# A change to a kernel

A Trainium2 kernel in Tile for eight cores. Each change is traced through the code before it is run; then its result is given, and at the end why.

## The inputs

From the reference program:

~~~python
D_MODEL = 2048
BATCH = 1
SEQ = 256
DEPTH = 1
S5_WIDTH = D_MODEL // 4
S5_GROUP = 16
S5_GROUPS = S5_WIDTH // S5_GROUP
S5_STATE = 64
LRU_WIDTH = 3 * D_MODEL // 4
LRU_HEADS = 12
LRU_HEAD_DIM = LRU_WIDTH // LRU_HEADS
CONV_WIDTH = 4
LRU_C = 8.0
IN_COLS = S5_WIDTH + 2 * LRU_WIDTH + 2 * D_MODEL
MOE_GROUPS = 4
EXPERTS_PER_GROUP = 8
N_EXPERTS = MOE_GROUPS * EXPERTS_PER_GROUP
TOP_K = 2
EXPERT_FF = D_MODEL // 8
NORM_EPS = 1e-6
kernel_name = 'hybrid_s5_rglru_hmoe_block'
~~~

The reference program's inputs, by name, type and shape, before any split over the cores:

~~~text
x: bfloat16 [1, 256, 2048]
norm_mix_w: bfloat16 [1, 2048]
w_in: bfloat16 [1, 2048, 7680]
b_gate: bfloat16 [1, 4096]
s5_lam_re: bfloat16 [1, 32, 64]
s5_lam_im: bfloat16 [1, 32, 64]
s5_log_step: bfloat16 [1, 32]
s5_b_re: bfloat16 [1, 32, 64, 16]
s5_b_im: bfloat16 [1, 32, 64, 16]
s5_c_re: bfloat16 [1, 32, 16, 64]
s5_c_im: bfloat16 [1, 32, 16, 64]
s5_d: bfloat16 [1, 512]
s5_w_glu: bfloat16 [1, 512, 512]
s5_b_glu: bfloat16 [1, 512]
lru_conv_w: bfloat16 [1, 4, 1536]
lru_conv_b: bfloat16 [1, 1536]
lru_w_a: bfloat16 [1, 12, 128, 128]
lru_b_a: bfloat16 [1, 1536]
lru_w_x: bfloat16 [1, 12, 128, 128]
lru_b_x: bfloat16 [1, 1536]
lru_lambda: bfloat16 [1, 1536]
w_proj_s5: bfloat16 [1, 512, 2048]
w_proj_lru: bfloat16 [1, 1536, 2048]
w_out: bfloat16 [1, 2048, 2048]
norm_ffn_w: bfloat16 [1, 2048]
w_router_group: bfloat16 [1, 2048, 4]
b_router_group: bfloat16 [1, 4]
w_router_expert: bfloat16 [1, 2048, 32]
b_router_expert: bfloat16 [1, 32]
w_e_gate: bfloat16 [1, 32, 2048, 256]
w_e_up: bfloat16 [1, 32, 2048, 256]
w_e_down: bfloat16 [1, 32, 256, 2048]
norm_final_w: bfloat16 [2048]
~~~

## The kernel

This version passes the check below. Parts that the changes do not touch are left out, as marked.

~~~python
import math
import concourse.bass as bass
from concourse import mybir
BF = mybir.dt.bfloat16
F32 = mybir.dt.float32
ACT = mybir.ActivationFunctionType
ALU = mybir.AluOpType
AX = mybir.AxisListType
# ... lines 9 to 15 stand in the diff
def input_shard_spec():
    return {
        "s5_lam_re": (None, ALL8, None),
# ... lines 19 to 36 left out
def kernel(tc, ins, outs):
    nc = tc.nc
    V, S, P, T = nc.vector, nc.scalar, nc.gpsimd, nc.tensor
    pid = nc.sync.partition_id()
    vpid = nc.vector.partition_id()
    head0 = nc.sync.snap(pid + pid // 2)
    headu = nc.sync.snap(pid // 2 * 3 + pid % 2 * 2)
# ... lines 44 to 49 stand in the diff
        tc.sbuf_pool(name="wts", bufs=1) as wp,
        tc.sbuf_pool(name="cst", bufs=1) as cp,
        tc.sbuf_pool(name="act", bufs=1) as ap,
        tc.sbuf_pool(name="rot", bufs=1) as rp,
# ... lines 54 to 60 stand in the diff
            with tc.collective(replica_groups=RG, shared_outs=[dst], sems=1) as cc:
                (r,) = cc.sems
                n = cc.remote_dma_broadcast_einops(dst, src, remote_sem=r, repeat=pattern, sizes=sizes)
                cc.wait_inc(r, n, acquire=[dst])
        def after(dma, other, why):
            tc.add_manual_dep(dma.ins, other.ins.name, mybir.DependencyInfo(mybir.DependencyClass.Sync, mybir.DependencyReason.DATA), reason=why)
        warm = cp.tile([128, 4], F32, name="warm")
        V.memset(warm[:], 0.5)
        S.activation(out=warm[:, 1:2], in_=warm[:, 0:1], func=ACT.Exp)
        zz = cp.tile([128, 512], BF, name="zz")
        V.memset(zz[:], 0.0)
        pw = cp.tile([128, 2], F32, name="pw")
        V.memset(pw[:, 0:1], -0.5)
        V.memset(pw[:, 1:2], 0.5)
        idf = cp.tile([128, 128], F32, name="idf")
        P.memset(idf[:], 0.0)
        P.affine_select(out=idf[:], in_=idf[:], pattern=[[-1, 128]], compare_op=ALU.not_equal, fill=1.0, base=0, channel_multiplier=1)
        idb = cp.tile([128, 128], BF, name="idb")
        P.tensor_copy(out=idb[:], in_=idf[:])
        x_sb = ap.tile([128, 2, 2048], BF, tag="C", name="x_sb")
# ... lines 81 to 90 left out
        itt = ap.tile([128, 256], F32, tag="yt", name="itt")
# ... lines 92 to 103 left out
        nc.sync.dma_start(out=wx, in_=w_in[:, :, bass.ds(head0 * 128 + 512, 256)])
        wu = wp.tile([128, 16, 64], BF, name="wu")
        nc.sync.dma_start(out=wu[:], in_=w_in[:, :, bass.ds(pid * 64, 64)])
        wax = cp.tile([128, 2, 2, 128], BF, name="wax")
        for i, nm in enumerate(("lru_w_a", "lru_w_x")):
            nc.sync.dma_start(out=wax[:, i], in_=ins[nm][0, bass.ds(head0, 2)].rearrange("h i j -> i h j"))
        lcw = cp.tile([128, 2, 4], BF, name="lcw")
        for k in range(4):
            nc.sync.dma_start(out=lcw[:, :, k], in_=ins["lru_conv_w"][0, k, bass.ds(head0 * 128, 256)].rearrange("(h p) -> p h", p=128))
# ... lines 113 to 115 left out
        for i, hd in enumerate((headu, heads)):
            nc.sync.dma_start(out=wy[:, :, 128 * i : 128 * i + 128], in_=w_in[:, :, bass.ds(hd * 128 + 2048, 128)])
# ... lines 118 to 120 left out
        for i in range(2):
            nc.sync.dma_start(
                out=bg[:, i, :], in_=ins["b_gate"][0, bass.ds(pid * 256 + 2048 * i, 256)].rearrange("(m p) -> p m", p=128)
            )
        for i in range(2):
            nc.sync.dma_start(out=wgt[:, i], in_=w_in[:, :, bass.ds(pid * 256 + 3584 + 2048 * i, 256)])
        wps = wp.tile([128, 4, 256], BF, name="wps")
# ... lines 128 to 134 stand in the diff
        wr = cp.tile([128, 2, 36], BF, name="wr")
        nc.sync.dma_start(out=wr[:, :, 0:4], in_=ins["w_router_group"][0].rearrange("(m p) e -> p m e", p=128))
        nc.sync.dma_start(out=wr[:, :, 4:36], in_=ins["w_router_expert"][0].rearrange("(m p) e -> p m e", p=128))
        nfr = cp.tile([128, 2], BF, name="nfr")
        nc.sync.dma_start(out=nfr[:], in_=ins["norm_ffn_w"][0, bass.ds(pid * 256, 256)].rearrange("(m p) -> p m", p=128))
        nfb = cp.tile([128, 256], BF, name="nfb")
        nc.sync.dma_start(out=nfb[:], in_=ins["norm_ffn_w"][0:1, bass.ds(pid * 256, 256)].to_broadcast([128, 256]))
        brt = cp.tile([128, 36], BF, name="brt")
        nc.sync.dma_start(out=brt[:, 0:4], in_=ins["b_router_group"][0:1, :].to_broadcast([128, 4]))
        nc.sync.dma_start(out=brt[:, 4:36], in_=ins["b_router_expert"][0:1, :].to_broadcast([128, 32]))
        wf4 = cp.tile([4, 512], BF, name="wf4")
        nc.sync.dma_start(out=wf4[:], in_=ins["norm_final_w"].rearrange("(j c) -> j c", j=4))
        wg = wp.tile([128, 4, 2, 16, 256], BF, name="wg")
        wd = wp.tile([128, 4, 2, 2048], BF, tag="w32", name="wd")
        chunks = []
        for e in range(4):
            for i, nm in enumerate(("w_e_gate", "w_e_up")):
                chunks.append((wg[:, e, i], ins[nm][0, e].rearrange("(p k) f -> p k f", k=16)))
        for e in range(4):
            chunks.append((wd[:, e], ins["w_e_down"][0, e].rearrange("(f p) d -> p f d", p=128)))
# ... lines 155 to 167 left out
        for _ in range(6):
            T.matmul(wps0[:], lhsT=idb[:], rhs=zz[:], start=True, stop=True)
        ssq = cp.tile([128, 2], F32, name="ssq")
        junk = ap.tile([128, 2048], BF, tag="B", name="junk")
        S.activation(out=junk[:], in_=x_sb[:, 0, :], func=ACT.Square, accum_out=ssq[:, 0:1])
        prm = cp.tile([128, 24, 2], F32, name="prm")
        (LR, LI, STP, EM, TH, RR, AB, SN, CS, NR, NI, DEN, CR, CI, T1, T2) = (prm[:, i, :] for i in range(16))
        V.tensor_copy(out=prm[:, 0:2, :], in_=lam[:])
# ... lines 176 to 178 left out
        V.tensor_tensor(out=TH, in0=LI, in1=STP, op=ALU.mult)
        V.tensor_tensor(out=EM, in0=LR, in1=STP, op=ALU.mult)
        nwf = cp.tile([128, 16], F32, name="nwf")
        V.tensor_copy(out=nwf[:], in_=nw[:])
# ... lines 183 to 185 left out
        V.tensor_scalar(out=an1[:, 1], in0=TH, scalar1=1.0 / TWO_PI, scalar2=MAGIC, op0=ALU.mult, op1=ALU.add)
        V.tensor_scalar(out=an1[:, 1], in0=an1[:, 1], scalar1=MAGIC, scalar2=None, op0=ALU.subtract)
        V.scalar_tensor_tensor(out=an1[:, 0], in0=an1[:, 1], scalar=-TWO_PI, in1=TH, op0=ALU.mult, op1=ALU.add)
        V.tensor_scalar(out=an1[:, 0], in0=an1[:, 0], scalar1=math.pi, scalar2=-math.pi, op0=ALU.min, op1=ALU.max)
        V.scalar_tensor_tensor(out=an1[:, 1], in0=an1[:, 0], scalar=-1.0, in1=an1[:, 0], op0=ALU.mult, op1=ALU.max)
        ang = ap.tile([128, 2, 256], F32, tag="t5", name="ang")
# ... lines 192 to 194 left out
        P.tensor_scalar(out=nrd[:], in0=ang[:], scalar1=1.0 / TWO_PI, scalar2=MAGIC, op0=ALU.mult, op1=ALU.add)
        P.tensor_scalar(out=nrd[:], in0=nrd[:], scalar1=-MAGIC, scalar2=-TWO_PI, op0=ALU.add, op1=ALU.mult)
        P.tensor_tensor(out=ang[:], in0=nrd[:], in1=ang[:], op=ALU.add)
        sn = ap.tile([128, 2, 256], F32, tag="sn", name="sn")
        cs = ap.tile([128, 2, 256], F32, tag="cs", name="cs")
        xl = ap.tile([128, 2, 259], F32, tag="xl", name="xl")
        P.memset(xl[:, :, 0:3], 0.0)
        xh = ap.tile([128, 2, 16, 256], BF, tag="A", name="xh")
        xts = [ps([128, 4, 2, 128], BF) for _ in range(4)]
        for k4 in range(4):
# ... lines 205 to 283 left out
        dg = ap.tile([128, 2, 128], F32, tag="t7", name="dg")
# ... lines 285 to 301 left out
        V.tensor_copy(out=rbc[:].rearrange("p (a t) -> p t a", t=2), in_=rps[:])
# ... lines 303 to 305 left out
        V.tensor_scalar(out=ang[:], in0=ang[:], scalar1=math.pi, scalar2=-math.pi, op0=ALU.min, op1=ALU.max)
        V.scalar_tensor_tensor(out=nrd[:], in0=ang[:], scalar=-1.0, in1=ang[:], op0=ALU.mult, op1=ALU.max)
        S.activation(out=sn[:], in_=ang[:], func=ACT.Sin)
        S.activation(out=cs[:], in_=nrd[:], func=ACT.Sin, scale=-1.0, bias=hpi[:])
        S.activation(out=sp[:, 3], in_=sp[:, 2], func=ACT.Ln)
        S.activation(out=warm[:, 2:3], in_=warm[:, 0:1], func=ACT.Tanh)
        P.tensor_scalar(out=sp[:, 4], in0=sp[:, 2], scalar1=-1.0, scalar2=None, op0=ALU.add)
        V.tensor_scalar(out=sp[:, 5], in0=sp[:, 4], scalar1=0.0, scalar2=None, op0=ALU.is_equal)
        P.tensor_tensor(out=sp[:, 4], in0=sp[:, 4], in1=sp[:, 5], op=ALU.add)
        V.reciprocal(out=sp[:, 4], in_=sp[:, 4])
        P.tensor_tensor(out=sp[:, 3], in0=sp[:, 3], in1=sp[:, 4], op=ALU.mult)
        P.tensor_tensor(out=sp[:, 3], in0=sp[:, 3], in1=sp[:, 5], op=ALU.add)
        P.tensor_tensor(out=sp[:, 3], in0=sp[:, 3], in1=sp[:, 1], op=ALU.mult)
        V.tensor_scalar(out=sp[:, 6], in0=sp[:, 6], scalar1=0.0, scalar2=None, op0=ALU.max)
        P.tensor_tensor(out=sp[:, 3], in0=sp[:, 3], in1=sp[:, 6], op=ALU.add)
        n4sp = cp.tile([128, 2], F32, name="n4sp")
        P.tensor_scalar(out=n4sp[:], in0=sp[:, 3], scalar1=-4.0, scalar2=None, op0=ALU.mult)
        hbg = cp.tile([128, 2, 2], F32, name="hbg")
        P.tensor_scalar(out=hbg[:], in0=bg[:], scalar1=0.5, scalar2=None, op0=ALU.mult)
        lcf = cp.tile([128, 2, 4], F32, name="lcf")
        V.tensor_copy(out=lcf[:], in_=lcw[:])
        V.tensor_copy(out=lpf[:, 1:4], in_=lpar[:, 1:4])
        lhb = cp.tile([128, 2, 2], F32, name="lhb")
        P.tensor_scalar(out=lhb[:], in0=lpf[:, 1:3, :], scalar1=0.5, scalar2=None, op0=ALU.mult)
# ... lines 330 to 339 left out
        for i in range(2):
            T.transpose(cps[:, i, :], cdb[:, i].rearrange("q j p -> q (j p)"), idf[0:64, 0:64])
        hbp = ps([64, 1])
        T.matmul(hbp[:], lhsT=dp[:].rearrange("p a q -> p (a q)"), rhs=dgf[:, 1:2], start=True, stop=True)
        uts = ap.tile([128, 2, 64], F32, tag="y1", name="uts")
        S.activation(out=uts[:], in_=utp[:], func=ACT.Copy)
        ups = ps([64, 256])
# ... lines 347 to 349 left out
        onb = cp.tile([128, 128], BF, name="onb")
        P.memset(onb[:], 1.0)
        upb = cp.tile([128, 128], BF, name="upb")
        P.memset(upb[:], 1.0)
        P.affine_select(out=upb[:], in_=upb[:], pattern=[[1, 128]], compare_op=ALU.is_gt, fill=0.0, base=0, channel_multiplier=-1)
        grp = cp.tile([128, 128], F32, name="grp")
        P.tensor_copy(out=grp[:], in_=idf[:])
        for d in (-96, -64, -32, 32, 64, 96):
            P.affine_select(out=grp[:], in_=grp[:], pattern=[[-1, 128]], compare_op=ALU.not_equal, fill=1.0, base=d, channel_multiplier=1)
        jsel = cp.tile([4, 128], BF, name="jsel")
        P.memset(jsel[:], 1.0)
        P.affine_select(out=jsel[:], in_=jsel[:], pattern=[[1, 128]], compare_op=ALU.is_ge, fill=0.0, base=0, channel_multiplier=-32)
        P.affine_select(out=jsel[:], in_=jsel[:], pattern=[[-1, 128]], compare_op=ALU.is_ge, fill=0.0, base=31, channel_multiplier=32)
        ngb = cp.tile([128, 128], BF, name="ngb")
# ... lines 364 to 373 stand in the diff
                for h in range(2):
                    rhs = xh[:, h, k, :] if m == 0 else xh[:, h, k, bass.ds(todd * 128, 128)]
                    T.matmul(yps2[m][:], lhsT=wy[:, k, 128 * m : 128 * m + 128], rhs=rhs, start=(k == 0 and h == 0), stop=(k == 15 and h == 1))
        cv = ap.tile([128, 2, 256], F32, name="cv")
        cvh = ap.tile([128, 2, 2, 256], BF, tag="u1", name="cvh")
        u = ap.tile([64, 256], F32, name="u")
        def conv(m):
            V.tensor_scalar(out=cv[:, m], in0=xl[:, m, 0:256], scalar1=lcf[:, m, 0:1], scalar2=lpf[:, 3, m : m + 1], op0=ALU.mult, op1=ALU.add)
            for k in range(1, 4):
                V.scalar_tensor_tensor(out=cv[:, m], in0=xl[:, m, k : k + 256], scalar=lcf[:, m, k : k + 1], in1=cv[:, m], op0=ALU.mult, op1=ALU.add)
            S.activation(out=cvh[:, 0, m], in_=cv[:, m], func=ACT.Copy)
        ymm(0, 0, 4)
        for t in range(2):
            T.transpose(ups[:, 128 * t : 128 * t + 128], uts[:, t, :], idf[:])
        ymm(0, 4, 12)
        brp = ps([128, 2, 256])
        bip = ps([128, 2, 256])
        V.tensor_copy(out=bdT[:], in_=bps[:])
        V.tensor_copy(out=hbgl[:], in_=hbp[:])
        conv(0)
        V.tensor_tensor(out=u[:], in0=ups[:], in1=rbc[0:64, :], op=ALU.mult)
        V.tensor_tensor(out=cvh[:, 1, 0], in0=cv[:, 0], in1=cvh[:, 0, 0], op=ALU.subtract)
# ... lines 396 to 399 left out
        V.tensor_tensor(out=cvh[:, 1, 1], in0=cv[:, 1], in1=cvh[:, 0, 1], op=ALU.subtract)
# ... lines 401 to 408 left out
        thr = ap.tile([128, 2, 256], F32, tag="t5", name="thr")
        thi = ap.tile([128, 2, 256], F32, tag="t6", name="thi")
        la = ap.tile([128, 2, 256], F32, tag="u3", name="la")
        lq = ap.tile([128, 2, 256], F32, tag="u2", name="lq")
# ... lines 413 to 417 left out
        S.activation(out=thr[:], in_=la[:], func=ACT.Square)
        C_, S_ = cs[:], sn[:]
        mm4 = ap.tile([128, 4, 2, 256], F32, tag="TT", name="mm4")
        m1, m2, m3, m4 = (mm4[:, i] for i in range(4))
        V.tensor_tensor(out=m1, in0=brp[:], in1=C_, op=ALU.mult)
        V.tensor_tensor(out=m2, in0=bip[:], in1=S_, op=ALU.mult)
        P.tensor_tensor(out=m1, in0=m1, in1=m2, op=ALU.add)
        V.tensor_tensor(out=m3, in0=bip[:], in1=C_, op=ALU.mult)
        V.tensor_tensor(out=m4, in0=brp[:], in1=S_, op=ALU.mult)
        P.tensor_tensor(out=m3, in0=m3, in1=m4, op=ALU.subtract)
        zr = ap.tile([128, 2, 256], F32, tag="t7", name="zr")
# ... lines 429 to 435 left out
        S.activation(out=warm[:, 2:3], in_=warm[:, 0:1], func=ACT.Sqrt)
        V.scalar_tensor_tensor(out=lq[:], in0=thr[:], scalar=1.0, in1=lq[:], op0=ALU.add, op1=ALU.mult)
        S.activation(out=lq[:], in_=lq[:], func=ACT.Sqrt, scale=-1.0)
        S.activation(out=warm[:, 3:4], in_=warm[:, 0:1], func=ACT.Tanh)
        V.tensor_tensor(out=m1, in0=zr[:], in1=C_, op=ALU.mult)
        P.tensor_tensor(out=m2, in0=zi[:], in1=S_, op=ALU.mult)
        V.tensor_tensor(out=m3, in0=zr[:], in1=S_, op=ALU.mult)
        P.tensor_tensor(out=m4, in0=zi[:], in1=C_, op=ALU.mult)
# ... lines 444 to 453 left out
        V.scalar_tensor_tensor(out=thi[:], in0=thi[:], scalar=1.0, in1=cv[:], op0=ALU.add, op1=ALU.mult)
        V.tensor_tensor(out=m1, in0=m1, in1=m2, op=ALU.subtract)
        V.tensor_tensor(out=m3, in0=m3, in1=m4, op=ALU.add)
# ... lines 457 to 476 left out
        branch = tc.collective(replica_groups=RG, shared_outs=[ys[:], lall[0][:], lall[1][:], mall0[:]], sems=5)
        cc = branch.__enter__()
        def send(i, dst, src, pattern, sizes=None):
            n = cc.remote_dma_broadcast_einops(dst, src, remote_sem=cc.sems[i], repeat=pattern, sizes=sizes)
            cc.wait_inc(cc.sems[i], n, acquire=[dst])
# ... lines 482 to 490 left out
        yt = ap.tile([64, 256], F32, tag="yt", name="yt")
# ... lines 492 to 505 left out
        S.activation(out=yhl[:, 0, :], in_=y1[:], func=ACT.Copy)
        S.activation(out=ytm[:], in_=ytm[:], func=ACT.Tanh, scale=GK)
        V.tensor_tensor(out=yhl[:, 1, :], in0=y1[:], in1=yhl[:, 0, :], op=ALU.subtract)
        send(2, yall, yhl[:].rearrange("p h t -> p (h t)"), S5PAT, {"a": 4, "p": 16})
        V.scalar_tensor_tensor(out=yg[:], in0=ytm[:], scalar=1.0, in1=yv[:], op0=ALU.add, op1=ALU.mult)
        V.tensor_tensor(out=pk[:, 0:256], in0=cvf[:, bass.ds(odd * 256, 256)], in1=yg[:, 0:256], op=ALU.mult)
        V.tensor_tensor(out=pk[:, 256:384], in0=cvf[:, bass.ds(256 - odd * 128, 128)], in1=yg[:, 256:384], op=ALU.mult)
        S.activation(out=lhl[:, 0], in_=pk[:], func=ACT.Copy)
        V.tensor_tensor(out=lhl[:, 1], in0=pk[:], in1=lhl[:, 0], op=ALU.subtract)
        for h in range(2):
            send(h, lall[h][:], lhl[:, h], "R p f -> S p R f")
# ... lines 517 to 521 left out
        gps = ps([64, 256])
# ... lines 523 to 525 left out
                    gps[:], lhsT=wglp[:, a].rearrange("p b q -> p (b q)"), rhs=yall[:, a, 256 * h : 256 * h + 256],
                    start=(a == 0 and h == 0), stop=(a == 3 and h == 1),
                )
# ... lines 529 to 535 stand in the diff
        send(3, s5a, s5o[:].rearrange("p h t -> p (h t)"), S5PAT, {"a": 4, "p": 16})
        mall = [mall0, ap.tile([128, 8, 2, 256], BF, tag="A", name="mall1")]
        b5 = [ps([128, 256]) for _ in range(2)]
        bl = [ps([128, 256]) for _ in range(2)]
        def b5_mm(m):
            c = slice(128 * m, 128 * m + 128)
# ... lines 542 to 544 left out
        def bl_mm(m, h):
            c = slice(128 * m, 128 * m + 128)
# ... lines 547 to 558 left out
        mhl = ap.tile([128, 2, 2, 256], BF, tag="u3", name="mhl")
        for m in range(2):
# ... lines 561 to 566 left out
            S.activation(out=mhl[:, m, 0], in_=mg[:, m], func=ACT.Copy, scale=0.125)
            lo = V.scalar_tensor_tensor(out=mhl[:, m, 1], in0=mg[:, m], scalar=0.125, in1=mhl[:, m, 0], op0=ALU.mult, op1=ALU.subtract)
            if m == 0:
                send(4, mall[m][:], mhl[:, m], "R p h f -> S p R h f")
                branch.__exit__(None, None, None)
                second = tc.collective(replica_groups=RG, shared_outs=[mall[1][:]], sems=2)
                cc = second.__enter__()
            else:
                for h in range(2):
                    send(h, mall[m][:, :, h], mhl[:, m, h], "R p f -> S p R f")
# ... lines 577 to 583 stand in the diff
        def wo_mm(m, t, hs_, first, last):
            for h in hs_:
                for r in range(8):
                    mm = T.matmul(
                        ops_[t][:], lhsT=mall[m][:, r, h, :].rearrange("p (a t) -> p t a", t=2)[:, t, :], rhs=wo[:, 2 * r + m, :],
# ... lines 589 to 591 left out
        for t in range(2):
            wo_mm(0, t, (0, 1), True, False)
        for t in range(2):
# ... lines 595 to 602 stand in the diff
        jk2 = ap.tile([128, 256], F32, tag="y1", name="jk2")
        nfrf = cp.tile([128, 2], F32, name="nfrf")
        V.tensor_copy(out=nfrf[:], in_=nfr[:])
        wrf = cp.tile([128, 2, 36], F32, name="wrf")
        V.tensor_copy(out=wrf[:], in_=wr[:])
        x2n = ap.tile([128, 2, 2, 128], F32, tag="t7", name="x2n")
        x2ts = [ps([128, 2, 128]) for _ in range(2)]
        lps = ps([128, 2, 36])
        for t in range(2):
            V.tensor_tensor(out=x2[:, t], in0=ops_[t][:], in1=xc[:, t], op=ALU.add)
            S.activation(out=jk2[:], in_=x2[:, t, :], func=ACT.Square, accum_out=rpt[:, t, 36:37])
            for m in range(2):
                T.transpose(x2ts[t][:, m, :], x2[:, t, 128 * m : 128 * m + 128], idf[:])
# ... lines 616 to 621 left out
        x2w = ap.tile([128, 2, 256], BF, tag="y0", name="x2w")
        V.tensor_tensor(out=x2w[:], in0=x2[:], in1=nfb[:].unsqueeze(1).to_broadcast([128, 2, 256]), op=ALU.mult)
        S.activation(out=x2b[:], in_=x2[:], func=ACT.Copy)
# ... lines 625 to 869 stand in the diff
~~~

## The check

Each version is built for the chip and then run in the instruction-level simulator with its race detector on. The run must end, and the outputs must be finite and agree with the reference within bounds. A version can fail by a data race, a semaphore race, a deadlock, NaN or inf, wrong values, a read of memory that it has not written, or a refusal by the build. The simulator fills memory that was never written with NaN and refuses most reads of bytes that still belong to an earlier tile. Tile gives a tile its slot at its first write; tiles of one tag take their slots in the order in which the code first writes them, while other ready work may be reordered; a deadlock over slots is found when the kernel is built.

## Change 1, to the kernel above

~~~diff
--- before.py
+++ after.py
@@ -9,7 +9,7 @@
 ALL8 = ("core_a", "core_b", "hbm")
 RG = [list(range(8))]
 EPS = 1e-6
-CAP = 32
+CAP = 64
 GK = math.sqrt(2.0 / math.pi)
 MAGIC = 12582912.0
 TWO_PI = 2.0 * math.pi
@@ -44,6 +44,7 @@
     heads = nc.sync.snap(pid // 2 * 3 + 1)
     tpid = nc.tensor.partition_id()
     todd = nc.tensor.snap(tpid % 2)
+    te4 = nc.tensor.snap(tpid * 4)
     gpid = nc.gpsimd.partition_id()
     ghead0 = nc.gpsimd.snap(gpid + gpid // 2)
     with (
@@ -54,7 +55,17 @@
         tc.psum_pool(name="ps", bufs=8) as pp,
     ):
         n_ps = [0]
+        banks = []
         def ps(shape, dt=F32):
+            if banks:
+                if dt == BF:
+                    return banks[0]
+                n_ps[0] += 1
+                flat = banks[1 + n_ps[0] % 6][:, 0 : math.prod(shape[1:])]
+                names = "abc"[: len(shape) - 1]
+                if len(names) == 1:
+                    return flat
+                return flat.rearrange(f"p ({' '.join(names)}) -> p {' '.join(names)}", **dict(zip(names, shape[1:])))
             n_ps[0] += 1
             return pp.tile(shape, dt, tag="ps", name=f"ps{n_ps[0]}")
         def gather(dst, src, pattern, sizes=None):
@@ -128,7 +139,7 @@
         nc.sync.dma_start(out=wps[:], in_=ins["w_proj_s5"][0].rearrange("(p a) c -> p a c", a=4))
         wpl = wp.tile([128, 12, 256], BF, name="wpl")
         nc.sync.dma_start(out=wpl[:], in_=ins["w_proj_lru"][0].rearrange("(h p) c -> p h c", p=128))
-        wo = wp.tile([128, 16, 256], BF, name="wo")
+        wo = wp.tile([128, 16, 256], BF, tag="wo", name="wo")
         nc.sync.dma_start(out=wo[:], in_=ins["w_out"][0].rearrange("(k p) c -> p k c", p=128))
         xc = ap.tile([128, 2, 256], BF, name="xcols")
         nc.sync.dma_start(out=xc[:], in_=xv[:, :, bass.ds(pid * 256, 256)])
@@ -364,10 +375,6 @@
         P.tensor_scalar(out=ngb[:], in0=idf[:], scalar1=-1024.0, scalar2=None, op0=ALU.mult)
         it = cp.tile([128, CAP], F32, name="it")
         P.iota(it[:], pattern=[[1, CAP]], base=-1024, channel_multiplier=0, allow_small_or_imprecise_dtypes=True)
-        esel = cp.tile([128, 4], F32, name="esel")
-        P.memset(esel[:], 1.0)
-        P.affine_select(out=esel[:], in_=esel[:], pattern=[[-32, 4]], compare_op=ALU.is_ge, fill=0.0, base=0, channel_multiplier=1)
-        P.affine_select(out=esel[:], in_=esel[:], pattern=[[32, 4]], compare_op=ALU.is_ge, fill=0.0, base=31, channel_multiplier=-1)
         yps2 = [ps([128, 256]), ps([128, 128])]
         def ymm(m, k0, k1):
             for k in range(k0, k1):
@@ -529,7 +536,7 @@
         g11 = gate_mm(1, 1)
         S.activation(out=yt[:], in_=gps[:], func=ACT.Tanh, scale=0.25, bias=hbgl[:])
         V.scalar_tensor_tensor(out=y1[:], in0=yt[:], scalar=1.0, in1=y1[:], op0=ALU.add, op1=ALU.mult)
-        s5o = ap.tile([64, 2, 256], BF, name="s5o")
+        s5o = ap.tile([64, 2, 256], BF, tag="u1", name="s5o")
         S.activation(out=s5o[:, 0, :], in_=y1[:], func=ACT.Copy)
         load_chunks(2, V.tensor_tensor(out=s5o[:, 1, :], in0=y1[:], in1=s5o[:, 0, :], op=ALU.subtract))
         gate_act(1, 1, g11)
@@ -577,7 +584,8 @@
                 second.__exit__(None, None, None)
         x2a = ap.tile([128, 2, 8, 256], BF, tag="C", name="x2a")
         rall = ap.tile([128, 8, 74], F32, tag="t8", name="rall")
-        third = tc.collective(replica_groups=RG, shared_outs=[x2a[:], rall[:]], sems=2)
+        redx = ap.tile([128, 2, 256], BF, tag="L1", name="redx")
+        third = tc.collective(replica_groups=RG, shared_outs=[x2a[:], rall[:], redx[:]], sems=3)
         cc = third.__enter__()
         load_chunks(2, lo)
         ops_ = [ps([128, 256]) for _ in range(2)]
@@ -595,8 +603,6 @@
             wo_mm(1, t, (0,), False, False)
         for t in range(2):
             wo_mm(1, t, (1,), False, True)
-        xpart = ap.tile([128, 2, 2048], BF, tag="TT", name="xpart")
-        P.memset(xpart[:], 0.0)
         x2 = ap.tile([128, 2, 256], F32, tag="xl", name="x2")
         x2b = ap.tile([128, 2, 256], BF, tag="yhl", name="x2b")
         rpt = ap.tile([128, 2, 37], F32, name="rpt")
@@ -625,245 +631,248 @@
         S.activation(out=warm[:, 1:2], in_=warm[:, 0:1], func=ACT.Sqrt)
         send(0, rall[:], rpt[:].rearrange("p t c -> p (t c)"), "R p f -> S p R f")
         send(1, x2a[:], x2w[:], "R p t c -> S p t R c")
+        n = cc.remote_dma_broadcast_einops(redx[:], x2b[:], remote_sem=cc.sems[2], rearrange="R (S q) t c -> S (R q) t c", sizes={"q": 16})
+        cc.wait_inc(cc.sems[2], n, acquire=[redx[:]])
         third.__exit__(None, None, None)
-        V.tensor_copy(out=xpart[:, :, bass.ds(vpid * 256, 256)], in_=x2b[:])
         wfp = ps([128, 512])
         T.matmul(wfp[:], lhsT=jsel[:], rhs=wf4[:], start=True, stop=True)
         wfs = ap.tile([128, 512], F32, tag="t6", name="wfs")
         S.activation(out=wfs[:], in_=wfp[:], func=ACT.Copy)
         wps1 = ps([128, 512])
-        for _ in range(20):
+        for _ in range(16):
             T.matmul(wps1[:], lhsT=idb[:], rhs=zz[:], start=True, stop=True)
+        rt = cp.tile([128, 2, 32], BF, name="rt")
+        rx = cp.tile([128, 8, 2, 32], BF, name="rx")
+        P.memset(rt[:], 0.0)
+        P.memset(rx[:], 0.0)
+        for t in range(2):
+            P.tensor_copy(out=rx[:, :, t].rearrange("p r (q i) -> p r q i", i=2)[:, :, :, t], in_=idf[:].rearrange("p (r q) -> p r q", r=8))
+            for r in range(8):
+                o = rt[:, t].rearrange("p (q i) -> p q i", i=2)[:, :, t]
+                P.tensor_tensor(out=o, in0=o, in1=idf[:, 16 * r : 16 * r + 16], op=ALU.add)
         rs = ap.tile([128, 2, 37], F32, name="rs")
         rsum = V.tensor_reduce(out=rs[:].rearrange("p t c -> p (t c)"), in_=rall[:].rearrange("p r c -> p c r"), axis=AX.X, op=ALU.add)
         load_chunks(12 - n_ch[0], rsum)
+        rq = cp.tile([128, 2], F32, name="rq")
         r2 = cp.tile([128, 2], F32, name="r2")
-        V.tensor_scalar(out=r2[:], in0=rs[:, :, 36], scalar1=1.0 / 2048, scalar2=EPS, op0=ALU.mult, op1=ALU.add)
-        S.activation(out=r2[:], in_=r2[:], func=ACT.Sqrt)
-        V.reciprocal(out=r2[:], in_=r2[:])
+        V.tensor_scalar(out=rq[:], in0=rs[:, :, 36], scalar1=1.0 / 2048, scalar2=EPS, op0=ALU.mult, op1=ALU.add)
+        S.activation(out=rq[:], in_=rq[:], func=ACT.Sqrt)
+        S.activation(out=warm[:, 3:4], in_=warm[:, 0:1], func=ACT.Exp)
         lg = ap.tile([128, 2, 36], F32, name="lg")
         for t in range(2):
-            V.scalar_tensor_tensor(out=lg[:, t, :], in0=rs[:, t, 0:36], scalar=r2[:, t : t + 1], in1=brt[:], op0=ALU.mult, op1=ALU.add)
+            V.scalar_tensor_tensor(out=lg[:, t, :], in0=brt[:], scalar=rq[:, t : t + 1], in1=rs[:, t, 0:36], op0=ALU.mult, op1=ALU.add)
         sm = ap.tile([128, 12, 2], F32, name="smr")
         gm = ap.tile([128, 2, 4], F32, name="gm")
         ge = ap.tile([128, 2, 4], F32, name="ge")
+        em = ap.tile([128, 2, 32], F32, name="em")
+        k1 = ap.tile([128, 2, 4], F32, name="k1")
+        top = ap.tile([128, 2, 8], F32, name="top")
+        kb = ap.tile([128, 2, 32], BF, name="kb")
         BIG = 1.0e30
         V.tensor_reduce(out=sm[:, 0], in_=lg[:, :, 0:4], axis=AX.X, op=ALU.max)
-        V.tensor_tensor(out=ge[:], in0=lg[:, :, 0:4], in1=sm[:, 0].unsqueeze(2).to_broadcast([128, 2, 4]), op=ALU.subtract)
-        V.tensor_scalar(out=gm[:], in0=ge[:], scalar1=0.0, scalar2=-BIG, op0=ALU.is_lt, op1=ALU.mult)
-        S.activation(out=ge[:], in_=ge[:], func=ACT.Exp)
-        em = ap.tile([128, 2, 32], F32, name="em")
-        V.tensor_tensor(
-            out=em[:].rearrange("p t (g e) -> p t g e", g=4), in0=lg[:, :, 4:36].rearrange("p t (g e) -> p t g e", g=4),
-            in1=gm[:].unsqueeze(3).to_broadcast([128, 2, 4, 8]), op=ALU.add,
-        )
-        k1 = ap.tile([128, 2, 32], F32, name="k1")
-        em2 = ap.tile([128, 2, 32], F32, name="em2")
-        V.tensor_reduce(out=sm[:, 2], in_=em[:], axis=AX.X, op=ALU.max)
-        V.tensor_tensor(out=k1[:], in0=em[:], in1=sm[:, 2].unsqueeze(2).to_broadcast([128, 2, 32]), op=ALU.is_equal)
-        V.scalar_tensor_tensor(out=em2[:], in0=k1[:], scalar=-BIG, in1=em[:], op0=ALU.mult, op1=ALU.add)
-        V.tensor_reduce(out=sm[:, 3], in_=em2[:], axis=AX.X, op=ALU.max)
-        kb = ap.tile([128, 2, 32], BF, name="kb")
-        V.tensor_tensor(out=kb[:], in0=em[:], in1=sm[:, 3].unsqueeze(2).to_broadcast([128, 2, 32]), op=ALU.is_ge)
+        V.tensor_tensor(out=gm[:], in0=lg[:, :, 0:4], in1=sm[:, 0].unsqueeze(2).to_broadcast([128, 2, 4]), op=ALU.is_lt)
+        for t in range(2):
+            V.scalar_tensor_tensor(
+                out=em[:, t].rearrange("p (g e) -> p g e", g=4), in0=gm[:, t].unsqueeze(2).to_broadcast([128, 4, 8]), scalar=-BIG,
+                in1=lg[:, t, 4:36].rearrange("p (g e) -> p g e", g=4), op0=ALU.mult, op1=ALU.add,
+            )
+        for t in range(2):
+            V.max(out=top[:, t], in_=em[:, t])
+        V.tensor_tensor(out=kb[:], in0=em[:], in1=top[:, :, 1:2].to_broadcast([128, 2, 32]), op=ALU.is_ge)
+        V.reciprocal(out=r2[:], in_=rq[:])
+        pos = ps([128, 2, 4])
+        kbo = [kb[:, t, bass.ds(te4, 4)] for t in range(2)]
+        T.matmul(pos[:, 0, :], lhsT=upb[:], rhs=kbo[0], start=True, stop=False)
+        T.matmul(pos[:, 0, :], lhsT=ngb[:], rhs=kbo[0], start=False, stop=True)
+        T.matmul(pos[:, 1, :], lhsT=upb[:], rhs=kbo[1], start=True, stop=False)
+        T.matmul(pos[:, 1, :], lhsT=ngb[:], rhs=kbo[1], start=False, stop=False)
+        T.matmul(pos[:, 1, :], lhsT=onb[:], rhs=kbo[0], start=False, stop=True)
+        sel = ap.tile([128, 2, 4, CAP], BF, tag="u1", name="sel")
+        selg = ap.tile([128, 2, 4, CAP], BF, tag="u2", name="selg")
+        selw = ap.tile([128, 2, 4, CAP], BF, tag="u3", name="selw")
+        def select(where):
+            for t in range(2):
+                V.tensor_tensor(
+                    out=sel[:, t], in0=it[:].unsqueeze(1).to_broadcast([128, 4, CAP]),
+                    in1=where[:, t].unsqueeze(2).to_broadcast([128, 4, CAP]), op=ALU.is_equal,
+                )
+                V.tensor_scalar(out=selg[:, t], in0=sel[:, t], scalar1=r2[:, t : t + 1], scalar2=None, op0=ALU.mult)
+        select(pos)
+        hx = ap.tile([128, 8192], BF, tag="A", name="hx")
+        hs = hx[:, 0:4096].rearrange("p (k s) -> p k s", k=16)
+        x2v = x2a[:].rearrange("p t r (q k) -> p t k (r q)", k=16)
+        swT = ap.tile([128, 2, 2, 128], BF, tag="yt", name="swT")
+        ae = ap.tile([128, 4, 2, CAP], BF, tag="y0", name="ae")
+        ysb = ap.tile([128, 2, 2048], BF, tag="B", name="ysb")
+        mk = ap.tile([128, 2, 4], F32, name="mk")
         mkb = ap.tile([128, 2, 4], BF, name="mkb")
-        V.tensor_copy(out=mkb[:], in_=kb[:, :, bass.ds(vpid * 4, 4)])
-        pos = ps([128, 2, 4])
-        T.matmul(pos[:, 0, :], lhsT=upb[:], rhs=mkb[:, 0, :], start=True, stop=False)
-        T.matmul(pos[:, 0, :], lhsT=ngb[:], rhs=mkb[:, 0, :], start=False, stop=True)
-        T.matmul(pos[:, 1, :], lhsT=upb[:], rhs=mkb[:, 1, :], start=True, stop=False)
-        T.matmul(pos[:, 1, :], lhsT=ngb[:], rhs=mkb[:, 1, :], start=False, stop=False)
-        T.matmul(pos[:, 1, :], lhsT=onb[:], rhs=mkb[:, 0, :], start=False, stop=True)
-        x2v = x2a[:].rearrange("p t r (q k) -> p t k (r q)", k=16)
-        sel = ap.tile([128, 2, 4, CAP], BF, tag="u1", name="sel")
-        xtr = ap.tile([128, 3, 2, 128], BF, tag="xl", name="xtr")
-        swT2, aes2, aeT2 = xtr[:, 0], xtr[:, 1], xtr[:, 2]
-        cps2 = ps([128, 32])
-        for t in range(2):
-            T.matmul(cps2[:], lhsT=onb[:], rhs=kb[:, t, :], start=(t == 0), stop=(t == 1))
+        cw4 = ap.tile([128, 2, 4], F32, name="cw4")
+        posb = ap.tile([128, 2, 4], F32, name="posb")
         cnt = cp.tile([128, 2], F32, name="cnt")
         cni = cp.tile([128, 1], mybir.dt.int32, name="cni")
-        posb = cp.tile([128, 8], F32, name="posb")
-        swT = ap.tile([128, 2, 128], BF, tag="yt", name="swT")[:]
-        hs = ap.tile([128, 16, 128], BF, tag="A", name="hs")
-        aes = ap.tile([128, 2, 128], BF, tag="u3", name="aes")[:]
-        aeT = ap.tile([128, 2, 128], BF, tag="u2", name="aeT")[:]
-        ys2 = ap.tile([128, 2, 2048], BF, tag="B", name="ys2")
-        ysb, ysb2 = ys2[:, 0], ys2[:, 1]
-        mk = ap.tile([128, 2, 4], F32, name="mk")
-        cw4 = ap.tile([128, 2, 4], F32, name="cw4")
-        sc = ap.tile([128, 2, 10], BF, name="sc")
-        ssl = cp.tile([128, 8], F32, name="ssl")
-        cwm = cp.tile([128, 8], F32, name="cwm")
-        def select(where):
-            V.tensor_tensor(
-                out=sel[:].rearrange("p t e s -> p (t e) s"), in0=it[:].unsqueeze(1).to_broadcast([128, 8, CAP]),
-                in1=where.unsqueeze(2).to_broadcast([128, 8, CAP]), op=ALU.is_equal,
-            )
+        cntp = ps([128, 32])
         def expert_inputs():
-            for k4 in range(4):
-                hp = ps([128, 4, 128])
-                for kk in range(4):
+            for k2 in range(8):
+                hp = ps([128, 2, 4 * CAP])
+                for kk in range(2):
                     for t in range(2):
-                        T.matmul(hp[:, kk], lhsT=x2v[:, t, 4 * k4 + kk], rhs=sel[:, t].rearrange("p e s -> p (e s)"), start=(t == 0), stop=(t == 1))
-                if k4 % 2 == 0:
-                    S.activation(out=hs[:, 4 * k4 : 4 * k4 + 4], in_=hp[:], func=ACT.Copy)
+                        T.matmul(hp[:, kk], lhsT=x2v[:, t, 2 * k2 + kk], rhs=selg[:, t].rearrange("p e s -> p (e s)"), start=(t == 0), stop=(t == 1))
+                if k2 % 2 == 0:
+                    S.activation(out=hs[:, 2 * k2 : 2 * k2 + 2], in_=hp[:], func=ACT.Copy)
                 else:
-                    V.tensor_copy(out=hs[:, 4 * k4 : 4 * k4 + 4], in_=hp[:])
-        def slot_transpose(swT):
-            swp = ps([128, 2, 128], BF)
+                    V.tensor_copy(out=hs[:, 2 * k2 : 2 * k2 + 2], in_=hp[:])
+        def slot_weights():
             for t in range(2):
-                T.transpose(swp[:, t, :], sel[:, t].rearrange("p e s -> p (e s)"), idb[:])
-            S.activation(out=swT, in_=swp[:], func=ACT.Copy)
-        def slot_scalars():
-            ssp = ps([128, 10])
+                V.tensor_tensor(out=selw[:, t], in0=sel[:, t], in1=cw4[:, t].unsqueeze(2).to_broadcast([128, 4, CAP]), op=ALU.mult)
+        def slot_transpose():
+            swp = ps([128, 2, 2, 128], BF)
             for t in range(2):
-                T.matmul(ssp[:], lhsT=sel[:, t].rearrange("p e s -> p (e s)"), rhs=sc[:, t, :], start=(t == 0), stop=(t == 1))
-            V.tensor_copy(out=ssl[:, 0:2], in_=ssp[:, 0:2])
-            V.tensor_tensor(
-                out=cwm[:].rearrange("p (h e) -> p h e", h=2), in0=ssp[:, 2:10].rearrange("p (h e) -> p h e", h=2),
-                in1=esel[:].unsqueeze(1).to_broadcast([128, 2, 4]), op=ALU.mult,
-            )
-            V.tensor_reduce(out=ssl[:, 4:5], in_=cwm[:], axis=AX.X, op=ALU.add)
-            V.scalar_tensor_tensor(out=ssl[:, 2:3], in0=ssl[:, 0:1], scalar=ssl[:, 1:2], in1=pw[:, 1:2], op0=ALU.add, op1=ALU.mult)
-            V.tensor_tensor(out=ssl[:, 3:4], in0=ssl[:, 2:3], in1=ssl[:, 2:3], op=ALU.mult)
-            V.scalar_tensor_tensor(out=ssl[:, 3:4], in0=ssl[:, 3:4], scalar=2.0, in1=ssl[:, 4:5], op0=ALU.mult, op1=ALU.mult)
-        def up_mm(f):
-            gu = ps([128, 2, 128])
-            for k in range(16):
-                for e in range(4):
-                    q = slice(CAP * e, CAP * e + CAP)
-                    T.matmul(gu[q], lhsT=hs[:, k, q], rhs=wg[:, e, :, k, 128 * f : 128 * f + 128], start=(k == 0), stop=(k == 15))
-            return gu
-        def up_act(f, gu, aes):
-            ta = rp.tile([128, 128], F32, name="ta")
-            S.activation(out=ta[:], in_=gu[:, 0], func=ACT.Tanh, scale=ssl[:, 2:3])
+                for pr in range(2):
+                    T.transpose(swp[:, t, pr, :], selw[:, t, 2 * pr : 2 * pr + 2, :].rearrange("p e s -> p (e s)"), idb[:])
+            V.tensor_copy(out=swT[:], in_=swp[:])
+        def expert_up(e):
+            gu = ps([128, 2, 2, CAP])
+            for i in range(2):
+                for f in range(2):
+                    for k in range(16):
+                        T.matmul(
+                            gu[:, i, f, :], lhsT=wg[:, e, i, k, 128 * f : 128 * f + 128], rhs=hs[:, k, CAP * e : CAP * e + CAP],
+                            start=(k == 0), stop=(k == 15),
+                        )
+            ta = rp.tile([128, 2, CAP], F32, name="ta")
+            S.activation(out=ta[:], in_=gu[:, 0], func=ACT.Tanh, scale=0.5)
             V.scalar_tensor_tensor(out=ta[:], in0=ta[:], scalar=1.0, in1=gu[:, 0], op0=ALU.add, op1=ALU.mult)
-            V.scalar_tensor_tensor(out=aes[:, f], in0=ta[:], scalar=ssl[:, 3:4], in1=gu[:, 1], op0=ALU.mult, op1=ALU.mult)
-        def act_transpose(f, aes, aeT):
-            atp = ps([128, 128], BF)
-            T.transpose(atp[:], aes[:, f], idb[:])
-            S.activation(out=aeT[:, f], in_=atp[:], func=ACT.Copy)
-        def down_mm(dp_, j, f, aeT):
-            for e in range(4):
-                q = slice(CAP * e, CAP * e + CAP)
-                T.matmul(dp_[q], lhsT=aeT[:, f, q], rhs=wd[:, e, f, 512 * j : 512 * j + 512], start=(f == 0), stop=(f == 1))
-        def down_copy(dp_, j, ysb):
-            if j % 2 == 0:
-                S.activation(out=ysb[:, 512 * j : 512 * j + 512], in_=dp_[:], func=ACT.Copy)
-            else:
-                V.tensor_copy(out=ysb[:, 512 * j : 512 * j + 512], in_=dp_[:])
-        def scatter(j, dst, swT, ysb):
-            c = slice(512 * j, 512 * j + 512)
+            V.scalar_tensor_tensor(out=ae[:, e], in0=ta[:], scalar=0.5, in1=gu[:, 1], op0=ALU.mult, op1=ALU.mult)
+        def expert_down(j):
+            for pr in range(2):
+                dp_ = ps([128, 512])
+                for f in range(2):
+                    for e2 in range(2):
+                        e = 2 * pr + e2
+                        T.matmul(
+                            dp_[64 * e2 : 64 * e2 + 64, :], lhsT=ae[:, e, f, :], rhs=wd[:, e, f, 512 * j : 512 * j + 512],
+                            start=(f == 0), stop=(f == 1),
+                        )
+                if pr == 0:
+                    S.activation(out=ysb[:, pr, 512 * j : 512 * j + 512], in_=dp_[:], func=ACT.Copy)
+                else:
+                    V.tensor_copy(out=ysb[:, pr, 512 * j : 512 * j + 512], in_=dp_[:])
+        def scatter(j, put):
             for t in range(2):
                 op = ps([128, 512])
-                pe = t == 1
-                if pe:
-                    T.matmul(op[:], lhsT=idb[:], rhs=xpart[:, t, c], start=True, stop=False)
-                T.matmul(op[:], lhsT=swT[:, t, :], rhs=ysb[:, c], start=not pe, stop=True)
-                if pe:
-                    S.activation(out=dst[:, t, c], in_=op[:], func=ACT.Copy)
-                else:
-                    V.tensor_tensor(out=dst[:, t, c], in0=op[:], in1=xpart[:, t, c], op=ALU.add)
-        select(pos[:].rearrange("p t e -> p (t e)"))
+                c = slice(512 * j, 512 * j + 512)
+                for pr in range(2):
+                    T.matmul(op[:], lhsT=swT[:, t, pr, :], rhs=ysb[:, pr, c], start=(pr == 0), stop=(pr == 1))
+                put(t, c, op)
         expert_inputs()
-        slot_transpose(swT)
-        V.tensor_tensor(out=sm[:, 4], in0=sm[:, 3], in1=sm[:, 2], op=ALU.subtract)
+        for t in range(2):
+            T.matmul(cntp[:], lhsT=onb[:], rhs=kb[:, t, :], start=(t == 0), stop=(t == 1))
+        expert_up(0)
+        pid4 = vpid * 4
+        V.tensor_copy(out=mkb[:], in_=kb[:, :, bass.ds(pid4, 4)])
+        V.tensor_tensor(out=k1[:], in0=em[:, :, bass.ds(pid4, 4)], in1=top[:, :, 0:1].to_broadcast([128, 2, 4]), op=ALU.is_equal)
+        V.tensor_tensor(out=ge[:], in0=lg[:, :, 0:4], in1=sm[:, 0].unsqueeze(2).to_broadcast([128, 2, 4]), op=ALU.subtract)
+        V.tensor_tensor(out=ge[:], in0=ge[:], in1=r2[:].unsqueeze(2).to_broadcast([128, 2, 4]), op=ALU.mult)
+        V.tensor_tensor(out=sm[:, 4], in0=top[:, :, 1], in1=top[:, :, 0], op=ALU.subtract)
+        V.tensor_tensor(out=sm[:, 4], in0=sm[:, 4], in1=r2[:], op=ALU.mult)
+        S.activation(out=ge[:], in_=ge[:], func=ACT.Exp)
         S.activation(out=sm[:, 5], in_=sm[:, 4], func=ACT.Exp)
         V.tensor_reduce(out=sm[:, 1], in_=ge[:], axis=AX.X, op=ALU.add)
-        V.tensor_copy(out=mk[:], in_=k1[:, :, bass.ds(vpid * 4, 4)])
         V.tensor_scalar(out=sm[:, 6], in0=sm[:, 5], scalar1=1.0, scalar2=None, op0=ALU.add)
         V.tensor_tensor(out=sm[:, 6], in0=sm[:, 6], in1=sm[:, 1], op=ALU.mult)
         V.reciprocal(out=sm[:, 7], in_=sm[:, 6])
         V.tensor_tensor(out=sm[:, 8], in0=sm[:, 7], in1=sm[:, 5], op=ALU.mult)
         V.tensor_tensor(out=sm[:, 9], in0=sm[:, 7], in1=sm[:, 8], op=ALU.subtract)
         V.tensor_tensor(out=cw4[:], in0=mkb[:], in1=sm[:, 8].unsqueeze(2).to_broadcast([128, 2, 4]), op=ALU.mult)
-        V.tensor_tensor(out=mk[:], in0=mk[:], in1=sm[:, 9].unsqueeze(2).to_broadcast([128, 2, 4]), op=ALU.mult)
+        V.tensor_tensor(out=mk[:], in0=k1[:], in1=sm[:, 9].unsqueeze(2).to_broadcast([128, 2, 4]), op=ALU.mult)
         V.tensor_tensor(out=cw4[:], in0=cw4[:], in1=mk[:], op=ALU.add)
-        V.tensor_copy(out=sc[:, :, 0], in_=r2[:])
-        V.tensor_tensor(out=sc[:, :, 1], in0=r2[:], in1=sc[:, :, 0], op=ALU.subtract)
-        V.tensor_copy(out=sc[:, :, 2:6], in_=cw4[:])
-        V.tensor_tensor(out=sc[:, :, 6:10], in0=cw4[:], in1=sc[:, :, 2:6], op=ALU.subtract)
-        gu0 = up_mm(0)
-        slot_scalars()
-        V.tensor_copy(out=posb[:], in_=pos[:].rearrange("p t e -> p (t e)"))
-        V.tensor_reduce(out=cnt[:, 0:1], in_=cps2[:], axis=AX.X, op=ALU.max)
-        V.tensor_scalar(out=cnt[:, 1:2], in0=cnt[:, 0:1], scalar1=1.0 / CAP, scalar2=-16.75 / CAP, op0=ALU.mult, op1=ALU.add)
+        slot_weights()
+        expert_up(1)
+        V.tensor_copy(out=posb[:], in_=pos[:])
+        V.tensor_reduce(out=cnt[:, 0:1], in_=cntp[:], axis=AX.X, op=ALU.max)
+        V.tensor_scalar(out=cnt[:, 1:2], in0=cnt[:, 0:1], scalar1=1.0 / CAP, scalar2=-(CAP / 2 + 0.75) / CAP, op0=ALU.mult, op1=ALU.add)
         V.tensor_scalar(out=cnt[:, 1:2], in0=cnt[:, 1:2], scalar1=MAGIC, scalar2=MAGIC, op0=ALU.add, op1=ALU.subtract)
         V.tensor_scalar(out=cni[:], in0=cnt[:, 1:2], scalar1=0.0, scalar2=None, op0=ALU.max)
-        rounds = nc.values_load(cni[0:1, 0:1], min_val=0, max_val=7)
-        up_act(0, gu0, aes)
-        up_act(1, up_mm(1), aes)
+        expert_up(2)
+        slot_transpose()
+        expert_up(3)
+        prt = ap.tile([128, 2, 2048], BF, tag="TT", name="prt")
+        redt = wp.tile([128, 4, 2, 512], BF, tag="wo", name="redt")
+        fq = ap.tile([128, 512], F32, tag="t5", name="fq")
+        fs = cp.tile([128, 1], F32, name="fs")
+        def put_part(t, c, op):
+            if t == 1:
+                S.activation(out=prt[:, t, c], in_=op[:], func=ACT.Copy)
+            else:
+                V.tensor_copy(out=prt[:, t, c], in_=op[:])
+        expert_down(0)
+        for j in range(4):
+            if j < 3:
+                expert_down(j + 1)
+            scatter(j, put_part)
+        def exchange(dst, src):
+            with tc.collective(replica_groups=RG, shared_outs=[dst], sems=4) as cc:
+                for j in range(4):
+                    n = cc.remote_dma_broadcast_einops(
+                        dst[:, j], src[:, :, 512 * j : 512 * j + 512], remote_sem=cc.sems[j], rearrange="R (S q) t c -> S (R q) t c", sizes={"q": 16},
+                    )
+                    cc.wait_inc(cc.sems[j], n, acquire=[dst[:, j]])
+        exchange(redt[:], prt[:])
+        fps = ps([128, 512])
+        for i in range(4):
+            for j in range(4):
+                c, t = i // 2, i % 2
+                T.matmul(
+                    fps[32 * j : 32 * j + 32, 256 * c : 256 * c + 256], lhsT=rx[:, 2 * j + c, t], rhs=redx[:, t, :],
+                    start=(i == 0), stop=False, skip_group_check=True,
+                )
         def extra_round():
             V.tensor_scalar(out=it[:], in0=it[:], scalar1=float(CAP), scalar2=None, op0=ALU.add)
-            select(posb[:])
+            select(posb)
             expert_inputs()
-            slot_transpose(swT2)
-            gx = up_mm(0)
-            slot_scalars()
-            up_act(0, gx, aes2)
-            up_act(1, up_mm(1), aes2)
-            act_transpose(0, aes2, aeT2)
-            act_transpose(1, aes2, aeT2)
-            dx = [ps([128, 512]) for _ in range(4)]
+            slot_weights()
+            slot_transpose()
+            for e in range(4):
+                expert_up(e)
+            def put_extra(t, c, op):
+                V.tensor_tensor(out=xpart[:, t, c], in0=op[:], in1=xpart[:, t, c], op=ALU.add)
             for j in range(4):
-                for f in range(2):
-                    down_mm(dx[j], j, f, aeT2)
-                down_copy(dx[j], j, ysb2)
-                if j:
-                    scatter(j - 1, xpart, swT2, ysb2)
-            scatter(3, xpart, swT2, ysb2)
+                expert_down(j)
+                scatter(j, put_extra)
+        rounds = nc.values_load(cni[0:1, 0:1], min_val=0, max_val=3)
+        red2 = hx[:, 4096:8192].rearrange("p (j t c) -> p j t c", j=4, t=2)
         with tc.If(rounds > 0):
-            extra_round()
-            with tc.If(rounds > 1):
-                with tc.For_i(1, rounds):
-                    extra_round()
-        prt = ap.tile([128, 4096], BF, tag="A", name="prt")
-        part = prt[:].rearrange("p (t d) -> p t d", t=2)
-        redt = ap.tile([128, 8, 512], BF, tag="C", name="redt")
-        fq = ap.tile([128, 512], F32, tag="t5", name="fq")
-        fs = cp.tile([128, 1], F32, name="fs")
-        act_transpose(0, aes, aeT)
-        dps = [ps([128, 512]) for _ in range(4)]
+            xpart = ap.tile([128, 2, 2048], BF, tag="TT", name="xpart")
+            P.memset(xpart[:], 0.0)
+            fixed = [ps([128, 2, 2, 128], BF)] + [ps([128, 512]) for _ in range(6)]
+            banks.extend(fixed)
+            with tc.For_i(0, rounds):
+                extra_round()
+            banks.clear()
+            exchange(red2, xpart[:])
+            V.tensor_tensor(out=redt[:], in0=redt[:], in1=red2, op=ALU.add)
+        S.activation(out=warm[:, 1:2], in_=warm[:, 0:1], func=ACT.Sqrt)
         for j in range(4):
-            down_mm(dps[j], j, 0, aeT)
-        act_transpose(1, aes, aeT)
-        for j in range(4):
-            down_mm(dps[j], j, 1, aeT)
-            down_copy(dps[j], j, ysb)
-            if j:
-                scatter(j - 1, part, swT, ysb)
-        scatter(3, part, swT, ysb)
-        fps = ps([128, 512])
-        S.activation(out=warm[:, 1:2], in_=warm[:, 0:1], func=ACT.Sqrt)
-        with tc.collective(replica_groups=RG, shared_outs=[redt[:]], sems=4) as cc:
-            for j in range(4):
-                dst = redt[32 * j : 32 * j + 32]
-                n = cc.remote_dma_broadcast_einops(
-                    dst, part[:, :, 512 * j : 512 * j + 512], remote_sem=cc.sems[j], rearrange="R (S q) t c -> S (q t) R c", sizes={"q": 16},
-                )
-                cc.wait_inc(cc.sems[j], n, acquire=[dst])
-        for h in range(2):
-            b = slice(64 * h, 64 * h + 64)
-            for r in range(8):
-                k = slice(0, 64 * h + 64)
-                T.matmul(fps[b, :], lhsT=idb[k, b], rhs=redt[k, r, :], start=(r == 0), stop=(r == 7))
-            S.activation(out=fq[b, :], in_=fps[b, :], func=ACT.Square, accum_out=fs[b, :])
+            b = slice(32 * j, 32 * j + 32)
+            for t in range(2):
+                T.matmul(fps[b, :], lhsT=rt[:, t], rhs=redt[:, j, t], start=False, stop=(t == 1), skip_group_check=True)
+        S.activation(out=fq[:], in_=fps[:], func=ACT.Square, accum_out=fs[:])
         tot = ps([128, 1])
         T.matmul(tot[:], lhsT=grp[:], rhs=fs[:], start=True, stop=True)
         fr = cp.tile([128, 1], F32, name="fr")
         V.tensor_scalar(out=fr[:], in0=tot[:], scalar1=1.0 / 2048, scalar2=EPS, op0=ALU.mult, op1=ALU.add)
         S.activation(out=fr[:], in_=fr[:], func=ACT.Sqrt)
         V.reciprocal(out=fr[:], in_=fr[:])
-        fo = ap.tile([128, 512], BF, tag="t7", name="fo")
+        fo = ap.tile([128, 2, 256], BF, tag="t7", name="fo")
         fall = ap.tile([128, 2, 8, 256], BF, tag="B", name="fall")
         with tc.collective(replica_groups=RG, shared_outs=[fall[:]], sems=2) as cc:
             for h in range(2):
                 c = slice(256 * h, 256 * h + 256)
-                V.scalar_tensor_tensor(out=fo[:, c], in0=fps[:, c], scalar=fr[:], in1=wfs[:, c], op0=ALU.mult, op1=ALU.mult)
-                n = cc.remote_dma_broadcast_einops(fall[:, h], fo[:, c], remote_sem=cc.sems[h], repeat="R p f -> S p R f")
+                V.scalar_tensor_tensor(out=fo[:, h], in0=fps[:, c], scalar=fr[:], in1=wfs[:, c], op0=ALU.mult, op1=ALU.mult)
+                n = cc.remote_dma_broadcast_einops(fall[:, h], fo[:, h], remote_sem=cc.sems[h], repeat="R p f -> S p R f")
                 cc.wait_inc(cc.sems[h], n, acquire=[fall[:, h]])
-        ov = outs[0][0].rearrange("(s p) (j h c) -> j h p s c", p=32, j=4, h=2)
+        ov = outs[0][0].rearrange("(s p) (q h c) -> h q p s c", p=32, h=2, q=4)
         for h in range(2):
-            for j in range(4):
-                (nc.sync if j % 2 == 0 else nc.scalar).dma_start(out=ov[j, h], in_=fall[32 * j : 32 * j + 32, h])
+            for q in range(4):
+                (nc.sync if q % 2 == 0 else nc.scalar).dma_start(out=ov[h, q], in_=fall[32 * q : 32 * q + 32, h])
         order.__exit__(None, None, None)
~~~

### Trace

1. The hunks in order.
- `CAP` 32 to 64.
- `te4`, a TensorE register holding `tpid * 4`.
- `ps` gains `banks`, which serves views of fixed PSUM tiles.
- `wo` gets tag "wo"; `esel` goes; `s5o` moves to tag "u1".
- `redx` (tag "L1") joins `third`, with a third semaphore.
- The early `xpart` and its memset go.
- The tail is rewritten. New are `rt`, `rx`, an unscaled `lg`, `V.max`, `kbo`, `select`/`selg`/`selw`, per-expert up and down, `prt` (TT), `redt` (tag "wo"), `fps` summed in two stages, and a loop in `If` with its own exchange into half of `hx`.

2. Routing. `lg = brt * rq + rs` is the old logit times `rq`, which is positive, so order is kept. The softmax inputs return to scale in `ge * r2` and `(top1 - top0) * r2`. Masked groups get about -1e30, which is finite, and both of the two largest lie among the 8 experts of the chosen group. `V.max` writes 8 values per `t` into `top[:, t]`; columns 0 and 1 are read. `r2` is written by `V.reciprocal(out=r2[:], in_=rq[:])` before `selg` and `ge` use it.

3. Does `kbo` stay within `kb`? Core 0 gives columns 0..3, core 7 gives 28..31. The register belongs to the tensor engine, which issues the matmul; `mkb` and `k1` use `vpid * 4` on the vector engine.

4. Slots at `CAP` 64. `pos` is the rank minus 1024 where chosen, and `it` runs -1024..-961. An unchosen token has a rank of 0 or more and matches nothing. The count bias is -(32.75)/64. A count of 64 gives 0.488, rounded to 0; 65 gives 0.504, rounded to 1; 256 gives 3.488, rounded to 3. That matches `max_val=3`, and 4 x 64 covers 256 tokens.

5. PSUM sizes. `hp` is 2 x 256 fp32 = 2048 bytes, exactly one bank. `gu` is 1024 bytes, `swp` 2 x 2 x 128 bf16 = 1024, `dp_` and `op` 2048. In `gu` the four groups run one after another, and the next `start` clears bits, not finished data, as the Trainium skill's PSUM page states. In `dp_`, `f` is the outer loop and `e2` picks partitions 0-63 or 64-127. Those are disjoint quadrants, so e2=1's start leaves e2=0's bits alone.

6. Expert indices. `x2v` at `k` gives d = 16p + k, the row order of `wg` under "(p k) f". The result `gu[:, i, f]` has row p equal to feature 128f + p, matching `wd` under "(f p) d". `ysb` partition 64*e2 + s under `pr` equals the transpose of `selw[:, t, 2pr:2pr+2]`. The gate is (tanh(g/2)+1)*g*0.5*up. The token scale is inside `selg` and the combine weight inside `selw`. Both round to bf16, where the old form kept a remainder; that is about 0.2 percent per factor, of the order of roundings already made to `hs` and `ysb`.

7. Are writers in time? `cw4` is complete before `slot_weights()`; `slot_transpose()` follows; `swT` is then read by `scatter`. `posb` copies `pos` after `expert_up(1)`, and extra rounds read `posb`. The `pos` bank is held while eight `hp` and two `gu` rotate through the other seven, and none of them needs `pos` released, so no slot cycle follows. Every use of `esel` stood in `slot_scalars`, which also goes.

8. `redx`. Core S receives rows 16S+q of each R at partition 16R+q. The source `x2b` is written by the `S.activation` before the sends. Is `redx` read early? `cc.wait_inc(cc.sems[2], n, acquire=[redx[:]])` stands before its matmuls, and sems 0 and 1 belong to the other two sends, so no increments mix. The earlier holder of "L1" is in left-out lines.

9. The sum in `fps`. `rx[p, r, t, 2q+t]` is 1 at p = 16r+q, so r = 2j+c places residual column 256(2j+c) at columns 256c of block j. `rt` is 1 where p mod 16 = q and sums the eight sources of `redt[16R+q, j, t]`. Bits: for one quadrant j, i=0 clears the bank in that quadrant and writes columns 0-255. i=1 adds. i=2 (`start=False`) meets clear bits at columns 256-511 and overwrites. i=3 adds. Later `rt` matmuls meet set bits on all 512 columns and add. Could j=1's start erase j=0's bits? They are cleared per bank and quadrant, and each j is one quadrant, so no.

10. Output. Block row is 2q+t, token 32S+2q+t, as `ov` has with p=32. Column 512j+256h+c is `(q h c)`. `wfs` from `jsel` follows p//32 = j, and `grp` sums rows equal mod 32. These agree.

11. Tag reuse. `prt` (8 KiB) takes TT after `mall0` (8 KiB), then `xpart` after `prt`'s sends. `redt` is 8 KiB in `wo`'s 8 KiB slot, with `wo_mm` long done. `hx` is 16 KiB, as `xh` was in "A". `ae` and `x2w` are both 1 KiB in "y0", and the `x2w` send precedes. `swT` fits "yt"; `sel`, `selg`, `selw` are 1 KiB each in 2 KiB tags; `s5o` follows `cvh`. Fixed growth is `rx` 1024 and `rt` 128 bytes plus a few small tiles, against `s5o` 1024, `em2` 256 and most of `k1` freed. Growth is about nil.

12. The `If`. Do cores agree on entering? `cntp` sums all tokens over all 32 experts from the same `rall` in the same rank order, so `rounds` is equal everywhere and every core joins or skips the inner exchange. PSUM inside: seven fixed tiles plus the live `fps` make exactly 8. `n_ps % 6` gives indices 1..6, and index 0 serves only `swp`. Reuse of one bank by successive views is reuse of one tile, so its accesses are tracked.

13. Inside the `If`, `xpart` is zeroed first, `put_extra` adds only later slots, `hs` uses columns 0-4095 and `red2` 4096-8191. `redt += red2` stands before the `rt` matmuls. Is `red2` read unwritten? Four semaphore waits with `acquire=[dst[:, j]]` cover its four parts. How the builder treats a collective inside `If`, and fixed tiles first written in `For_i`, is not settled by the printed lines; the Trainium skill does not say.

14. Engine legality. GpSimd touches only SBUF (`rt`, `rx`, `xpart`). Each vector instruction takes at most one PSUM tensor: `select` pairs `it` with `pos`, and the `ta` steps pair SBUF with `gu`. The vector and scalar writes of the new tail go to SBUF.

15. Weighing. No certain fault was met. The riskiest access is the `start=False` accumulation into `fps` across the `If`, closed by `start=(i == 0)` per quadrant and the clear bits at columns 256-511. The residual doubt is the collective and fixed banks inside the conditional, and some bf16 rounding of the weights. The forecast is a pass.

Verdict before the run: it passes the check (chance of passing: 73 in 100).

### Result

The version passed the check.

## Why change 1 passed

A near version deadlocked:

~~~text
concourse.bass_interp.DeadlockException: Deadlock detected!
Tile ps69_1762 (needed by I-1742, BassTileConditionalBlock from kernel.py::834) is waiting for a slot of tag 'ps' of pool 'ps' (bufs=8); only 1 of that tag's slots is held (by ps68_1711), but this control-flow block can't start until as many are free as its body uses.
If the tiles on a line above must be live at the same time, raise bufs= for their tag or give some of them another tag.
Core 0, ins I-2185, InstActivation from kernel.py::841 deadlocked waiting for instruction I-1742, BassTileConditionalBlock from kernel.py::834 to start in instruction I-2185
[cut]
~~~

From that version to this one:

~~~diff
--- before.py
+++ after.py
@@ -56,5 +56,15 @@
     ):
         n_ps = [0]
+        banks = []
         def ps(shape, dt=F32):
+            if banks:
+                if dt == BF:
+                    return banks[0]
+                n_ps[0] += 1
+                flat = banks[1 + n_ps[0] % 6][:, 0 : math.prod(shape[1:])]
+                names = "abc"[: len(shape) - 1]
+                if len(names) == 1:
+                    return flat
+                return flat.rearrange(f"p ({' '.join(names)}) -> p {' '.join(names)}", **dict(zip(names, shape[1:])))
             n_ps[0] += 1
             return pp.tile(shape, dt, tag="ps", name=f"ps{n_ps[0]}")
@@ -835,6 +845,9 @@
             xpart = ap.tile([128, 2, 2048], BF, tag="TT", name="xpart")
             P.memset(xpart[:], 0.0)
+            fixed = [ps([128, 2, 2, 128], BF)] + [ps([128, 512]) for _ in range(6)]
+            banks.extend(fixed)
             with tc.For_i(0, rounds):
                 extra_round()
+            banks.clear()
             exchange(red2, xpart[:])
             V.tensor_tensor(out=redt[:], in0=redt[:], in1=red2, op=ALU.add)
~~~

The easiest place to break is the PSUM slot count at the `tc.If(rounds > 0)` block. `fps` gets its `start=True` write before the block and is used after it, by the `rt` matmuls that add to it and by the `ACT.Square` activation that reads it. It therefore holds one of the eight "ps" slots across the block. The near version let `extra_round` draw its own tiles: 8 `hp`, 1 `swp`, 4 `gu`, 8 `dp_` and 8 `op`, or 29 tiles in one tag.

Its message states the rule: the block "can't start until as many are free as its body uses". Only `ps68_1711` was held, so seven were free and the body must have needed eight. `ps68` is `fps`: the names count the calls of `ps`, `ps69` is the first tile drawn in the body, and `fps = ps([128, 512])` is the last call before it. The blocked `I-2185` InstActivation at line 841 is the `warm` Sqrt activation, the first line after the block, since the hunk puts `xpart` at 835 and the block's last line at 840. The slot could not be freed first, because the last uses of `fps` come after the block: the `rt` matmuls that add to it read `redt`, which the block writes.

Here `fixed` takes one BF tile and six F32 tiles, seven in all. While `banks` is filled, `ps` returns views of these (`banks[0]` or `banks[1 + n_ps[0] % 6]`) and opens nothing new. Seven plus `fps` is eight, so the block can start. `banks.clear()` returns `ps` to the pool, and `tot` then draws a real tile.

On a chip. No chip run of this version is shown, and a pass in the simulator leaves that open.

The trace in hindsight. The forecast was right. Step 12 decided it: "seven fixed tiles plus the live `fps` make exactly 8". The count is correct, though the rule that the whole block waits for that many free slots came only with the message, and step 15 ranked the `start=False` accumulation as riskier.

Step 7 is false in "two `gu` rotate through the other seven". `cntp` is first written before `expert_up(0)` and read after `expert_up(1)`, so `pos` and `cntp` hold two slots and six remain for the two `gu`. The conclusion stands.

The pass settles step 13's doubt about building a collective in `If` and `fixed` tiles first written in `For_i`. Whether the arm was entered is not printed. Step 8 left the earlier holder of "L1" to left-out lines.

To carry over. When a Tile control-flow block draws tiles from a tag that also holds a tile live across the block, check that the slots its body uses plus the held ones do not exceed `bufs`.
